# A change to a kernel

A Trainium2 kernel in Tile. Each change is traced through the code before it is run; then its result is given, and at the end why.

## The inputs

From the reference program:

~~~python
D_MODEL = 1024
BATCH = 1
SEQ = 1024
DEPTH = 1
CTX_LEN = 256
GRID_W = 64
RET_HEADS = 4
RET_DK = 128
RET_DV = 128
RET_QK = RET_HEADS * RET_DK
RET_V = RET_HEADS * RET_DV
DIFF_HEADS = 4
DIFF_HD = 64
DIFF_DV = 2 * DIFF_HD
DIFF_QK = DIFF_HEADS * 2 * DIFF_HD
DIFF_V = DIFF_HEADS * DIFF_DV
MIX_WIDTH = RET_V + DIFF_V
IN_COLS = 2 * RET_QK + 2 * RET_V + 2 * DIFF_QK + DIFF_V
D_FF = 2816
CONV_WIDTH = 3
CHUNK = 128
Q_BLOCK = 128
ROPE_BASE = 10000.0
EPS = 1e-6
GN_EPS = 1e-5
N_MOD = 6
kernel_name = "hybrid_retention_diffattn_dit_layer"
_drawn_inputs = setup_inputs
def setup_inputs(seed: int = 0) -> dict:
    key = jax.random.key(seed)
    ks = jax.random.split(key, 20)
    f32 = jnp.float32
    D = D_MODEL
    a = 5.0 + jnp.arange(RET_HEADS, dtype=f32)
    base_logit = jnp.log(2.0 ** a - 1.0)
    return {
        "x": jax.random.normal(ks[0], (BATCH, SEQ, D), f32),
        "c": jax.random.normal(ks[1], (BATCH, D), f32),
        "ctx": jax.random.normal(ks[2], (BATCH, CTX_LEN, D), f32),
        "c_ctx": jax.random.normal(ks[3], (D,), f32),
        "w_mod": jax.random.normal(ks[4], (DEPTH, D, N_MOD * D), f32) * (0.5 * D ** -0.5),
        "b_mod": jax.random.normal(ks[5], (DEPTH, N_MOD * D), f32) * 0.02,
        "norm1_g": 1.0 + 0.02 * jax.random.normal(ks[6], (DEPTH, D), f32),
        "w_in": jax.random.normal(ks[7], (DEPTH, D, IN_COLS), f32) * D ** -0.5,
        "ret_decay_logit": base_logit[None, None, :] + 0.1 * jax.random.normal(ks[8], (DEPTH, 2, RET_HEADS), f32),
        "ret_gn_g": 1.0 + 0.02 * jax.random.normal(ks[9], (DEPTH, 2, RET_V), f32),
        "diff_lambda": 0.1 * jax.random.normal(ks[10], (DEPTH, 4, DIFF_HD), f32),
        "diff_subln_g": 1.0 + 0.02 * jax.random.normal(ks[11], (DEPTH, DIFF_V), f32),
        "w_out": jax.random.normal(ks[12], (DEPTH, MIX_WIDTH, D), f32) * MIX_WIDTH ** -0.5,
        "norm2_g": 1.0 + 0.02 * jax.random.normal(ks[13], (DEPTH, D), f32),
        "w_up": jax.random.normal(ks[14], (DEPTH, D, 2 * D_FF), f32) * D ** -0.5,
        "conv_w": jax.random.normal(ks[15], (DEPTH, CONV_WIDTH, 2 * D_FF), f32) * CONV_WIDTH ** -0.5,
        "conv_b": 0.02 * jax.random.normal(ks[16], (DEPTH, 2 * D_FF), f32),
        "w_down": jax.random.normal(ks[17], (DEPTH, D_FF, D), f32) * D_FF ** -0.5,
        "final_g": 1.0 + 0.02 * jax.random.normal(ks[18], (D,), f32),
    }
def setup_inputs(seed=0):
    import zlib
    import numpy as np
    out = dict(_drawn_inputs(seed))
    spreads = {}
    factors = {'norm1_g': 6.214,
     'ret_gn_g': 8.0,
     'diff_lambda': 5.072,
     'diff_subln_g': 8.0,
     'norm2_g': 8.0,
     'conv_b': 8.0,
     'final_g': 2.903}
    for name, (base, spread) in spreads.items():
        noise = np.random.default_rng([zlib.crc32(name.encode()), seed]).standard_normal(out[name].shape)
        drawn = base * np.exp(spread * noise) if base else spread * noise
        out[name] = __import__('jax').numpy.asarray(drawn.astype(out[name].dtype))
    for name, factor in factors.items():
        out[name] = (out[name] * factor).astype(out[name].dtype)
    return out
~~~

## The kernel

This version passes the check below. Parts that the changes do not touch are left out, as marked.

~~~python
import itertools
from contextlib import ExitStack, nullcontext
import concourse.bass as bass
import concourse.tile as tile
from concourse import mybir
from concourse._compat import with_exitstack
F32 = mybir.dt.float32
F32R = mybir.dt.float32r
BF16 = mybir.dt.bfloat16
AF = mybir.ActivationFunctionType
ALU = mybir.AluOpType
AX = mybir.AxisListType
# ... lines 13 to 16 left out
KD = D // P
L = 1024
NT = L // P
# ... lines 20 to 23 left out
H = 4
# ... lines 25 to 51 left out
TAIL = 2
# ... lines 53 to 57 left out
OPS = dict(S="scores", M="least", E="exp", R="ratio", C="combine", T="turn", K="turned", V="values", O="out", Q="square", f="rstd", n="norm", Y="final", h="high", l="low")
TAU = dict(S0=0.6383, M0=1.1607, E0=1.3358, S1=0.0000, M1=0.2496, E1=0.5394, R=1.5264, C=1.9075, T0=2.7282, K0=2.9894, T1=2.0034, K1=2.3845, T2=2.5020, K2=2.8031, V0=3.2166, V1=3.3979, V2=3.4379, O=3.5960, Q=3.7453, f=4.1465, n=4.3243, Y=4.9985, h=5.1177, l=5.1770)
FORCE = (mybir.EngineType.PE, mybir.EngineType.DVE, mybir.EngineType.Activation, mybir.EngineType.SP)
# ... lines 61 to 79 left out
):
# ... lines 81 to 100 left out
    def in_order(start, engines=FORCE, end=None):
        last = {}
        for ins in nc.cur_bb.bb.instructions[start:end]:
            if ins.engine not in engines:
                continue
            if ins.engine in last:
                tc.add_manual_dep(ins, last[ins.engine].name, mybir.DependencyInfo(mybir.DependencyClass.NoSync, mybir.DependencyReason.DATA), reason="order")
            last[ins.engine] = ins
    def passes(ps, lt, rt, first, last, more=False):
        lh, ll = lt
        rh, rl = rt
        mm(ps, lh, rh, start=first, stop=False, skip_group_check=more)
# ... lines 113 to 134 left out
    with ExitStack() as p1:
# ... lines 136 to 143 left out
        ps_a = psl.enter_context(tc.tile_pool(name="psa1", bufs=2, space=PSUM))
        pst = psx.enter_context(tc.tile_pool(name="pst1", bufs=3, space=PSUM))
# ... lines 146 to 191 left out
        def load_rope(kind, eng=nc.sync):
            rtab = rp.tile([P, 2, L], F32, name="rtab")
            eng.dma_start(out=rtab, in_=rope[:, kind])
            return rtab
        def load_kvg(h, g, nm, r0, n, bufs=3):
# ... lines 197 to 203 left out
        def state_step(dst, prev, pu, h, d):
            if prev is None:
                marks["last"] = nc.vector.tensor_copy(dst, pu).ins
            else:
                marks["last"] = nc.vector.scalar_tensor_tensor(out=dst, in0=prev, scalar=cd[:, d * H + h : d * H + h + 1], in1=pu, op0=ALU.mult, op1=ALU.add).ins
# ... lines 209 to 215 left out
        class Step:
# ... lines 217 to 225 left out
            def first_state(self):
# ... lines 227 to 231 left out
                for c in range(NTC):
                    dst = rt.tile([P, P], F32, name="Sf")
                    state_step(dst, prev, pu[:, c, :], self.h, 0)
                    prev = dst
# ... lines 236 to 264 left out
            def turn(self):
                pt = pst.tile([P, P], F32, name="pyt", tag="tr")
                n = len(nc.cur_bb.bb.instructions)
                nc.tensor.transpose(pt, self.y, ident)
                marks["pyt"] = nc.cur_bb.bb.instructions[n:]
                c = self.t % 2 * P
                o = (self.t % 4 - 1) * P
                if self.t >= 4:
                    if c == 0:
                        steps["out"] = rt.tile([P, 2, 2 * P], F32, name="yrf", tag="yr")
                    nc.scalar.copy(steps["out"][:, 0, c : c + P], pt)
# ... lines 276 to 281 left out
                nc.scalar.copy(hi, pt)
                nc.vector.tensor_tensor(out=lo, in0=pt, in1=r32(hi), op=ALU.subtract)
# ... lines 284 to 297 left out
        def states_after(seq, waiting, ask):
            kv = ahead = prev = Sb = None
            for h, c in seq + [(None, None)]:
# ... lines 301 to 306 left out
                if cur is not None:
# ... lines 308 to 314 left out
                    dst = rt.tile([P, P], F32, name="S0", tag="Sf") if cc == 1 else Sb[:, NT - 1 if cc == 0 else cc - 3, :]
                    state_step(dst, prev, pu, hc, 1)
                    prev = dst
# ... lines 318 to 355 left out
        def weight_blocks():
            shared = rp.tile([P, 2, 2, 512], F32, name="g1", tag="rtab")
            g1 = shared[:, 0]
            blocks = {}
            def behind(ins):
                tc.add_manual_dep(ins, marks["pn"].name, mybir.DependencyInfo(mybir.DependencyClass.Sync, mybir.DependencyReason.DATA), reason="later")
# ... lines 362 to 369 left out
            def kept(dst, o):
                nc.gpsimd.dma_start(out=dst, in_=o)
# ... lines 372 to 377 left out
            for c in range(4):
# ... lines 379 to 382 left out
                    load(2, 0, True)
                    load(2, 1, True)
                    yield
                    load(3, 0, True)
                    yield
                wa, wb = blocks[c, 0], blocks.get((c, 1))
                for half in range(2):
                    yield
                    gated(wa, half)
                    if c % 2 and not half:
                        load(c, 1)
                        wb = blocks[c, 1]
                yield
                t1 = er.tile([P, 512], F32, name="t1", tag=("xa", "xb")[c % 2])
                with tc.issue_after(marks["last"]):
                    nc.vector.tensor_tensor(out=t1, in0=wa[:, 1, :], in1=wa[:, 0, :], op=ALU.subtract)
                kept(t1_d[c], t1)
                for half in range(2):
                    yield
                    gated(wb, half)
                kept(w2_d[c], wb)
                yield
                nc.vector.tensor_tensor(out=wa[:, 1, :], in0=wb[:, 1, :], in1=wa[:, 1, :], op=ALU.subtract)
                kept(w13_d[c], wa)
        def natural(wget, lhs, tiles, finish):
            for t in tiles:
                pt = mm_tile("pn")
                for k in range(KD):
                    passes(pt, lhs(t, k), wget(k, 0, 512), k == 0, k == KD - 1)
                    tick()
                finish(t, pt)
        def store_to(dst, func=AF.Copy, scale=1.0, c0=0, center=False):
            def fin(t, pt):
                st = ev.tile([P, 4, P], F32, name="st", bufs=3)
                marks["pn"] = nc.scalar.activation(st.rearrange("p h e -> p (h e)"), pt, func, scale=scale).ins
                if center:
                    mu = ev.tile([P, 32], F32, name="mu")[:, 0:4]
                    nc.vector.tensor_reduce(out=mu, in_=st, axis=AX.X, op=ALU.add)
                    nc.vector.tensor_scalar(out=mu, in0=mu, scalar1=1.0 / P, scalar2=None, op0=ALU.mult)
                    nc.vector.tensor_tensor(out=st, in0=st, in1=mu.unsqueeze(2).to_broadcast([P, 4, P]), op=ALU.subtract)
                nc.sync.dma_start(out=dst(c0 + t), in_=st)
            return fin
        def context_decayed(t, pt):
            for d, row in enumerate((ROW_KF[1], ROW_KB)):
                st = ev.tile([P, 4, P], F32, name="st", bufs=3)
                nc.vector.scalar_tensor_tensor(out=st, in0=pt.rearrange("p (h e) -> p h e", e=P), scalar=RET_SCALE, in1=kd[:, :, d].unsqueeze(2).to_broadcast([P, H, P]), op0=ALU.mult, op1=ALU.mult)
                nc.sync.dma_start(out=kvg_d[0][:, :, row, t, :], in_=st)
        def decayed(xa, h, hf):
            o = er.tile([P, 4, 2, P], F32, name="xq", tag="xhl")
            for d in range(2):
                nc.gpsimd.tensor_tensor(out=o[:, :, d], in0=xa.rearrange("p (t l) -> p t l", l=P), in1=qd[:, h, d].unsqueeze(1).to_broadcast([P, 4, P]), op=ALU.mult)
            nc.sync.dma_start(out=rqk_d[h][:, 4 * hf : 4 * hf + 4, 2:4], in_=o)
        def split_store(src, dst):
            n = src.shape[-1]
            hl = er.tile([P, 2, 512], F32R, name="xhl")
# ... lines 438 to 452 stand in the diff
            if blk == 32:
                split_store(xa, dst[h][:, :, :, c0 : c0 + 512])
            else:
                newest["sp"] = nc.sync.dma_start(out=dst[h][:, 4 * hf : 4 * hf + 4, :], in_=xa.rearrange("p (t l) -> p t l", l=P)).ins
            return xa
        def natural_copy(xa, h, hf):
            pk = pst.tile([P, 4, P], F32, name="pk", tag="tr")
            for i in range(4):
                nc.tensor.transpose(pk[:, i, :], xa[:, i * P : (i + 1) * P], ident)
            for d, row in enumerate((ROW_KF[0], ROW_KB)):
                st = ev.tile([P, 4, P], F32, name="st", bufs=3)
                nc.scalar.activation(st, pk, AF.Copy, scale=kd[:, h, d : d + 1])
                for i in range(2):
                    nc.sync.dma_start(out=kvg_d[1 + 2 * hf + i][:, h, row], in_=st[:, 2 * i : 2 * i + 2, :])
        def transposed(wget, dst, rtab, blk, scale, col0, order, nat=False, also=None):
            todo = []
            for h, hf in order:
                pt = mm_tile("pl")
                for k in range(KD):
                    passes(pt, wget(k, h * P, (h + 1) * P), tuple(hT[a][hf][:, k, :] for a in range(2)), k == 0, k == KD - 1)
# ... lines 473 to 479 stand in the diff
                    todo.append((xa, h, hf))
            for late_one in todo:
                natural_copy(*late_one)
        maccs, newest = {}, {}
        def after(engine):
            return tc.issue_after(newest[engine]) if engine in newest else nullcontext()
        def modulations():
            n_steps = 4 * KD
            wms = {}
            def step_load(n):
                wms[n] = m2p.tile([P, D], F32, name="wm2", bufs=3)
                with after("sp"):
                    nc.sync.dma_start(out=wms[n], in_=w_mod2[n // KD, n % KD])
            done = None
            for n in range(2):
                step_load(n)
            for n in range(n_steps):
                i, k = divmod(n, KD)
                if k == 0:
                    maccs[i] = m2p.tile([P, D], F32, name="macc", bufs=2)
                    nc.gpsimd.memset(maccs[i], 0.0)
                    nc.sync.dma_start(out=maccs[i][0:1, :], in_=rows[:, R_BMOD + (2 + i) * D : R_BMOD + (3 + i) * D])
                if n + 2 < n_steps:
                    step_load(n + 2)
                with after("dve"):
                    nc.vector.scalar_tensor_tensor(out=maccs[i], in0=wms.pop(n), scalar=csil[:, k, 0:1], in1=maccs[i], op0=ALU.mult, op1=ALU.add)
                for _ in range(MOD_TICKS):
                    if done is not None and k > 0:
                        next(done, None)
                    yield
                if k == KD - 1:
                    done = modulated2(i)
            for _ in range(MOD_TICKS):
                yield
            yield from done
        def modulated2(i):
            acc = maccs.pop(i)
            if i in (0, 3):
                dst = g1_d if i == 0 else g2_d
                for n in range(2):
                    pg = pst.tile([P, 512], F32, name="pg", tag="tr")
                    mm(pg, ones, acc[:, n * 512 : (n + 1) * 512], start=True, stop=True)
                    st = ev.tile([P, 512], F32, name="st", bufs=3)
                    nc.scalar.copy(st, pg)
                    nc.sync.dma_start(out=dst[:, n * 512 : (n + 1) * 512], in_=st)
                    yield
            else:
                pg = pst.tile([P, KD, 2], F32, name="pg2", tag="tr")
                for d in range(KD):
                    mm(pg[:, d, :], acc[:, d * P : (d + 1) * P], ones[:, 0:2], start=True, stop=True)
                    yield
                if i == 1:
                    nc.vector.tensor_copy(m2[:, 0, :], pg[:, :, 0])
                else:
                    nc.vector.tensor_scalar(out=m2[:, 1, :], in0=pg[:, :, 0], scalar1=1.0, scalar2=None, op0=ALU.add)
                    nc.vector.tensor_tensor(out=m2[:, 1, :], in0=m2[:, 1, :], in1=cl[:, COL_N2 : COL_N2 + KD], op=ALU.mult)
        by_head = [(h, hf) for h in range(H) for hf in range(2)]
        m2c = p1.enter_context(ExitStack())
        with ExitStack() as p0:
# ... lines 539 to 580 left out
            def modulate(tiles, d, who, hi, lo):
                n = len(tiles) * P
                pt = pst.tile([P, 512], F32, name="pt", tag="tr")
                for i, t in enumerate(tiles):
                    nc.tensor.transpose(pt[:, i * P : (i + 1) * P], t[:, d * P : (d + 1) * P], ident)
                sh = mcol[:, d, 0, who : who + 1]
                a = mcol[:, d, 1, who : who + 1]
                marks["high"] = nc.scalar.activation(hi, pt[:, :n], AF.Identity, scale=a, bias=sh).ins
                tmp = xp.tile([P, 512], F32, name="tmp", bufs=2)
                marks["full"] = nc.vector.tensor_scalar(out=tmp[:, :n], in0=pt[:, :n], scalar1=a, scalar2=sh, op0=ALU.mult, op1=ALU.add).ins
# ... lines 591 to 636 left out
            start = len(nc.cur_bb.bb.instructions)
# ... lines 638 to 733 left out
            in_order(start)
            assert next(halves2, None) is None
            turned_high, turned_full = marks["high"], marks["full"]
# ... lines 737 to 740 left out
        er = p1.enter_context(tc.tile_pool(name="er", bufs=2, reuse_waits="tile"))
        rp = p1.enter_context(tc.tile_pool(name="rp", bufs=1, reuse_waits="tile"))
# ... lines 743 to 752 left out
        rtab = load_rope(1)
# ... lines 754 to 756 left out
        transposed(wg, dk_d, rtab, 32, 1.0, LC, by_head[:3])
        for h in range(H):
            pt = mm_tile("pc")
            for k in range(KD):
                passes(pt[:, :LC], wg(k, h * P, (h + 1) * P), tuple(cT[a][:, k, :] for a in range(2)), k == 0, k == KD - 1)
                if k % 2:
                    tick()
            split_store(pt[:, :LC], dk_d[h][:, :, :, 0:LC])
        transposed(wg, dk_d, rtab, 32, 1.0, LC, by_head[3:])
        wg = stream_block(6)
        natural(wg, ctx_lhs, range(NTC), store_to(dv_row))
        with tc.tile_pool(name="rc0", bufs=1) as r0:
# ... lines 769 to 772 left out
            for dst, c0, n in ((dec, K_REL, H * 2 * P), (qd, K_Q, H * 2 * P), (mk, K_M, 2 * P)):
                nc.sync.dma_start(out=dst, in_=consts[:, c0 : c0 + n].rearrange("p (h d l) -> p h d l", d=2, l=P) if dst is not mk else consts[:, c0 : c0 + n].rearrange("p (d l) -> p d l", d=2))
# ... lines 775 to 802 left out
            nc.scalar.activation(cd, lg, AF.Exp, scale=float(P))
            for h in range(H):
                for d in range(2):
                    l1 = lg[:, d * H + h : d * H + h + 1]
                    nc.scalar.activation(dec[:, h, d, :], dec[:, h, d, :], AF.Exp, scale=l1)
                    nc.vector.tensor_tensor(out=dec[:, h, d, :], in0=dec[:, h, d, :], in1=mk[:, d, :], op=ALU.mult)
                    nc.scalar.activation(qd[:, h, d, :], qd[:, h, d, :], AF.Exp, scale=l1)
                    nc.scalar.activation(kd[:, h, d : d + 1], kd[:, h, d : d + 1], AF.Exp, scale=l1)
        wg = stream_block(1)
        rtab = load_rope(0)
        natural(wg, ctx_lhs, range(NTC), context_decayed)
        transposed(wg, [q[:, :, 1] for q in rqk_d], rtab, 64, RET_SCALE, 0, by_head, True)
        wg = stream_block(0)
        transposed(wg, [q[:, :, 0] for q in rqk_d], rtab, 64, 1.0, 0, by_head, also=decayed)
# ... lines 817 to 823 left out
        rt = rtx.enter_context(tc.tile_pool(name="rt", bufs=2, side="right", reuse_waits="tile"))
# ... lines 825 to 835 left out
        with tc.issue_after(marks["raw"]):
            rtab = load_rope(1)
        transposed(wg, dq_d, rtab, 32, -DIFF_SCALE, 0, by_head[: -TAIL - 2])
        mm_tiles[0] = itertools.cycle([ps_a])
        transposed(wg, dq_d, rtab, 32, -DIFF_SCALE, 0, by_head[-TAIL - 2 : -TAIL])
# ... lines 841 to 844 left out
        def loads(name, bufs=1, **kw):
            return aload.enter_context(tc.tile_pool(name=name, bufs=bufs, side="right", reuse_waits="tile", **kw))
        aq0, ak0, av, aq1, al = (loads(*args) for args in (("aq0",), ("ak0",), ("av", 2), ("aq1",), ("al", 2)))
# ... lines 848 to 853 left out
        class Unit:
            def __init__(self, i):
# ... lines 856 to 860 left out
                self.pa, self.p, self.pt, self.aT = {}, {}, {}, None
# ... lines 862 to 869 left out
            def exp(self, m):
                self.p[m] = al.tile([P, LK], F32, name=f"p{m}")
                self.exp_ins = nc.scalar.activation(self.p[m], self.pa[m][:, :LK], AF.Exp, scale=-1.0, bias=self.mt[:, m : m + 1], accum_out=self.s[:, m : m + 1]).ins
# ... lines 873 to 878 left out
            def turn(self, g):
                self.pt[g] = psa.tile([P, 4, P], F32, name="pt", tag="s", bufs=2)
                for i in range(min(4, NKT - 4 * g)):
                    nc.tensor.transpose(self.pt[g][:, i, :], self.p[0][:, (4 * g + i) * P : (4 * g + i + 1) * P], ident)
            def turned(self, g):
# ... lines 884 to 886 left out
                nc.scalar.copy(self.aT[:, 4 * g : 4 * g + n, :], self.pt[g][:, :n, :])
# ... lines 888 to 904 left out
            def norm(self):
                nc.scalar.activation(self.o, self.o, AF.Copy, scale=self.ss)
# ... lines 907 to 910 left out
            def high(self):
                nc.scalar.activation(self.y, self.py, AF.Copy, scale=self.gain)
            def low(self):
                if self.qt == 3:
                    opb[self.h] = op_tile("b", self.h)
                    nc.scalar.copy(opb[self.h][:, 0, :], yraw("y12", self.h))
                    later.append(dict(out=opb[self.h][:, 1, :], in0=yraw("y12", self.h), in1=r32(opb[self.h][:, 0, :]), op=ALU.subtract))
                if self.qt == 7:
                    s2, y22, y12 = (yraw(n, self.h) for n in ("s2", "y22", "y12"))
                    later.append(dict(out=s2, in0=y22, in1=yraw("s3", self.h), op=ALU.subtract))
                    later.append(dict(out=y12, in0=y12, in1=s2, op=ALU.subtract))
# ... lines 922 to 946 left out
                cur["v"] = av.tile([P, NKT, P], F32, name="va")
                nc.gpsimd.dma_start(out=cur["v"], in_=dv_d[:, h * P : (h + 1) * P].rearrange("(c p) e -> p c e", p=P))
            return dict(cur)
        warm = al.tile([P, 64], F32, name="warm", bufs=1)
        nc.scalar.activation(warm[:, 0:1], nlam, AF.Exp)
        fore = [load(i) for i in range(3)]
        for i in range(3):
            units[i] = Unit(i)
            vars(units[i]).update(fore[i])
        def begin(i, *todo):
            for op in todo:
                units[i].run(op)
                begun.add((i, op))
        class LastQueries:
            def __init__(self, h, hf):
                self.h, self.hf = h, hf
                self.pt = ps_a.tile([P, 512], F32, name="pl", tag="mm")
                self.xa = er.tile([P, 512], F32, name="xa")
                self.xb = er.tile([P, 512], F32, name="xb")
                self.cs, self.sn = (rtab[:, i, hf * 512 : (hf + 1) * 512] for i in range(2))
            def products(self, k0, k1):
                h = self.h
                for k in range(k0, k1):
                    passes(self.pt, wg(k, h * P, (h + 1) * P), tuple(hT[a][self.hf][:, k, :] for a in range(2)), k == 0, k == KD - 1)
            def swapped(self):
                for q in range(4):
                    nc.scalar.activation(self.xb[q * 32 : (q + 1) * 32, :], self.pt[(q ^ 1) * 32 : ((q ^ 1) + 1) * 32, :], AF.Copy, scale=-DIFF_SCALE)
            def cosine(self):
                nc.vector.scalar_tensor_tensor(out=self.xa, in0=self.pt, scalar=-DIFF_SCALE, in1=self.cs, op0=ALU.mult, op1=ALU.mult)
            def sine(self):
                nc.vector.tensor_tensor(out=self.xb, in0=self.xb, in1=self.sn, op=ALU.mult)
                nc.vector.tensor_tensor(out=self.xa, in0=self.xa, in1=self.xb, op=ALU.add)
            def high(self):
                self.hl = er.tile([P, 2, 512], F32R, name="xhl")
                nc.scalar.copy(self.hl[:, 0, :], self.xa)
            def low(self):
                nc.vector.tensor_tensor(out=self.hl[:, 1, :], in0=self.xa, in1=r32(self.hl[:, 0, :]), op=ALU.subtract)
            def store(self):
                c0 = self.hf * 512
                nc.sync.dma_start(out=dq_d[self.h][:, :, :, c0 : c0 + 512].rearrange("m p a l -> (m p) a l"), in_=r32(self.hl))
            def copied(self):
                nc.scalar.activation(self.xa, self.pt, AF.Copy, scale=-DIFF_SCALE)
            def swapped_by_dma(self):
                for q in range(4):
                    nc.sync.dma_start(out=self.xb[q * 32 : (q + 1) * 32, :], in_=self.xa[(q ^ 1) * 32 : ((q ^ 1) + 1) * 32, :])
            def rotated(self):
                self.hl = er.tile([P, 2, 512], F32R, name="xhl")
                hi, lo = (self.hl[:, i, :] for i in range(2))
                return [
                    nc.vector.tensor_tensor(out=self.xa, in0=self.xa, in1=self.cs, op=ALU.mult).ins,
                    nc.vector.tensor_tensor(out=self.xb, in0=self.xb, in1=self.sn, op=ALU.mult).ins,
                    nc.vector.tensor_tensor(out=self.xa, in0=self.xa, in1=self.xb, op=ALU.add).ins,
                    nc.scalar.copy(hi, self.xa).ins,
                    nc.vector.tensor_tensor(out=lo, in0=self.xa, in1=r32(hi), op=ALU.subtract).ins,
                ]
# ... lines 1002 to 1036 stand in the diff
    opp = ctx_y.enter_context(tc.tile_pool(name="opp", bufs=1, reuse_waits="tile"))
    wrS = ExitStack()
    wrp = wrS.enter_context(tc.tile_pool(name="wrp", bufs=7, reuse_waits="tile"))
    def op_tile(tag, k, name=None):
        return opp.tile([P, 2, 512], F32R, name=name or f"op{tag}{k}", tag=f"{tag}{k}")
    def op_tiles(tag, name):
        return [op_tile(tag, k, f"{name}{k}") for k in range(4)]
    PLACES = dict(s2=0, s3=2, y12=4, y22=6)
    raw_tiles = {}
    def yraw(n, k):
        key = n, k // 2
        if key not in raw_tiles:
            raw_tiles[key] = opp.tile([P, 2, 512], F32, name=f"{n}{k // 2}", tag=f"r{PLACES[n] + k // 2}")
        return raw_tiles[key][:, k % 2, :]
    opb, later = {}, []
    u_ops, v_ops, a_ops = {}, {}, {}
    def first_weights():
        srcs = [(u_ops, "u", c, w13_d[c][:, 0, :]) for c in range(4)] + [(v_ops, "v", c, w2_d[c][:, 0, :]) for c in range(4)]
        raws = []
        for i in range(len(srcs) + 3):
            k = i // 2
            if i < len(srcs):
                if i % 4 == 0:
                    yraw("s3", k)
                    nc.gpsimd.dma_start(out=raw_tiles["s3", k // 2], in_=yr_d[1][:, k : k + 2])
                if i % 2 == 0:
                    a_ops[k] = op_tile("a", k, "y11o")
                    nc.gpsimd.dma_start(out=a_ops[k], in_=yr_d[0][:, k])
                raws.append(wrp.tile([P, 512], F32, name="woraw"))
                nc.gpsimd.dma_start(out=raws[i], in_=srcs[i][3])
            if i >= 4 and i % 2 == 0:
                s3 = yraw("s3", k - 2)
                for a in range(2):
                    part = r32(a_ops[k - 2][:, a, :])
                    later.append(dict(out=s3, in0=(part, s3)[a], in1=(s3, part)[a], op=(ALU.subtract, ALU.add)[a]))
            if i >= 3:
                ops, tag, c, _ = srcs[i - 3]
                o = ops[c] = op_tile(tag, c)
                nc.scalar.copy(o[:, 0, :], raws[i - 3])
                later.append(dict(out=o[:, 1, :], in0=raws[i - 3], in1=r32(o[:, 0, :]), op=ALU.subtract))
            yield
    def next_op():
        if later:
            nc.gpsimd.tensor_tensor(**later.pop(0))
    prep = first_weights()
    with ExitStack() as p2:
        gap = p2.enter_context(tc.tile_pool(name="gap", bufs=1, reuse_waits="tile")).tile([P, GAP], F32, name="gap")
        at = p2.enter_context(tc.tile_pool(name="at", bufs=2, reuse_waits="tile"))
        psa = p2.enter_context(tc.tile_pool(name="psa", bufs=1, space=PSUM, reuse_waits="tile"))
        start = len(nc.cur_bb.bb.instructions)
        order = sorted(TAU.items(), key=lambda it: it[1] % 1.0)
        emitted = {}
        for n in range(n_units + 8):
            if 2 < n < n_units:
                units[n] = Unit(n)
                vars(units[n]).update(fore[n])
            for op, t in order:
                u = n - int(t)
                if 0 <= u < n_units and (u, op) not in begun:
                    emitted[u, op] = len(nc.cur_bb.bb.instructions)
                    units[u].run(op)
                if op == "f" and 8 <= n < n_units + 4:
                    next(prep, None)
                    with tc.issue_after(units[u].pool_ins.ins):
                        for _ in range(1 + (n > 18)):
                            next_op()
            if n == 5:
                first_aT.close()
                ak.append(loads("ak1"))
            if n + 3 < n_units:
                with tc.issue_after(units[n - 5].pool_ins.ins) if n >= 5 else nullcontext():
                    fore.append(load(n + 3))
        in_order(start)
        def between(first, ins, then):
            first, then = (nc.cur_bb.bb.instructions[emitted[k]] for k in (first, then))
# ... lines 1112 to 1118 stand in the diff
    while later:
        next_op()
    aload.close()
    wrS.close()
    ctx_r = ctx.enter_context(ExitStack())
    wst = ctx_r.enter_context(tc.tile_pool(name="wst", bufs=2, side="right"))
    wop = ctx_r.enter_context(tc.tile_pool(name="wop", bufs=6, side="right"))
    def split_op(src):
        hi = wop.tile([P, 4, P], F32R, name="whi")
        lo = wop.tile([P, 4, P], F32R, name="wlo")
        nc.scalar.copy(hi, src)
        nc.vector.tensor_tensor(out=lo, in0=src, in1=r32(hi), op=ALU.subtract)
        return hi, lo
    def raw_load(name, src, pool=None):
        o = (pool or wst).tile([P, KD, P], F32, name=name)
        nc.sync.dma_start(out=o, in_=src)
        return o
    def product(ps, op, tt, first):
        hi, lo = op
        for k in range(4):
            passes(ps, (hi[:, k, :], lo[:, k, :]), (tt[k][:, 0, :], tt[k][:, 1, :]), first and k == 0, k == 3, not first)
            tick()
    rawp = ExitStack()
    x1hp = rawp.enter_context(tc.tile_pool(name="x1h", bufs=1, side="right"))
    rwp = rawp.enter_context(tc.tile_pool(name="rwp", bufs=1, side="right"))
    x1lS = ExitStack()
    x1lp = x1lS.enter_context(tc.tile_pool(name="x1l", bufs=1, side="right"))
    xo = x1lS.enter_context(tc.tile_pool(name="xo", bufs=1, side="right"))
    x1 = [(x1lp if t < 4 else x1hp).tile([P, D], F32, name=f"x1_{t}") for t in range(NT)]
    raw0 = rwp.tile([P, KD, 512], F32, name="raw0")
    sm2 = rwp.tile([P, 64], F32, name="sm2")
    def x1_load(ts):
        for t in ts:
            nc.sync.dma_start(out=x1[t], in_=x[t * P : (t + 1) * P, :])
    C = 512
    left, right = slice(0, C), slice(C, D)
    def squared(t, c):
        nc.sync.dma_start(out=x1_d[t][:, c], in_=x1[t][:, c])
        sq = xo.tile([P, 512], BF16, name="sq2", bufs=2)
        first = c == (left if t < 4 else right)
        col = sm2[:, t : t + 1] if first else sm2[:, NT + t : NT + t + 1]
        nc.scalar.activation(sq, x1[t][:, c], AF.Square, scale=float(D) ** -0.5, accum_out=col)
        if first:
            nc.vector.tensor_scalar(out=col, in0=col, scalar1=EPS, scalar2=None, op0=ALU.add)
    def norm2(t):
        squared(t, right if t < 4 else left)
        rs = sm2[:, t : t + 1]
        nc.vector.tensor_tensor(out=rs, in0=rs, in1=sm2[:, NT + t : NT + t + 1], op=ALU.add)
        nc.gpsimd.tensor_tensor(out=rs, in0=rs, in1=mhalf[:, :1], op=ALU.pow)
        src = x1[t]
        if t >= 4:
            x1[t] = opp.tile([P, D], F32, name=f"xs{t}", tag=f"w{t - 4}")
        return nc.vector.tensor_scalar(out=x1[t], in0=src, scalar1=rs, scalar2=None, op0=ALU.mult).ins
    def turned(hf, d, raw, on_act):
        pt = turn_tile[0]()
        for i in range(4):
            nc.tensor.transpose(pt[:, i * P : (i + 1) * P], x1[4 * hf + i][:, d * P : (d + 1) * P], ident)
        if on_act:
            nc.scalar.activation(raw, pt, AF.Identity, scale=m2[:, 1, d : d + 1], bias=m2[:, 0, d : d + 1])
        else:
            nc.vector.tensor_scalar(out=raw, in0=pt, scalar1=m2[:, 1, d : d + 1], scalar2=m2[:, 0, d : d + 1], op0=ALU.mult, op1=ALU.add)
# ... lines 1180 to 1197 left out
    with ExitStack() as p3:
        psr = p3.enter_context(tc.tile_pool(name="psr", bufs=1, space=PSUM, side="right", reuse_waits="tile"))
        pso = p3.enter_context(tc.tile_pool(name="pso", bufs=1, space=PSUM, reuse_waits="tile"))
        def others(name):
            return [(psr if r < 2 else pso).tile([P, C], F32, name=f"{name}{r}", tag=f"o{r}") for r in range(4)]
        def out_product(ps, r, y, w, first):
            rs = slice(r * P, (r + 1) * P)
            for k in range(4):
                passes(ps, (y[k][:, 0, rs], y[k][:, 1, rs]), (w[k][:, 0, :], w[k][:, 1, :]), first and k == 0, k == 3, not first)
# ... lines 1207 to 1212 left out
        def c_ops(n):
            o = [wst.tile([P, 2, C], F32R, name=n, tag=("wra", "wrb")[k % 2]) for k in range(4)]
# ... lines 1215 to 1217 left out
        def raw_sums(n, tag):
            o = [wop.tile([P, C], F32, name=n, tag=tag) for _ in range(4)]
# ... lines 1220 to 1227 left out
        for r in range(2):
            psr.tile([P, C], F32, name="spare", tag=f"o{r}")
        w22raw, t1raw = raw_sums("w22", "whi"), raw_sums("t1", "wlo")
        x1_load(range(4))
        t2raw = [wop.tile([P, C], F32, name="t2", tag=("whi", "wlo")[k % 2]) for k in range(4)]
        for k in range(4):
            nc.vector.tensor_tensor(out=t2raw[k], in0=w22raw[k], in1=t1raw[k], op=ALU.subtract)
        chain = [psr.tile([P, C], F32, name=f"oc{r}", tag=f"c{r}") for r in (3, 0, 1, 2)]
# ... lines 1236 to 1286 left out
        for r in (3, 0, 1, 2):
            out_product(chain[r], r, y22o, t4o, False)
            added = to_x1(4 + r, left, chain[r])
            if r != 3:
                tc.add_manual_dep(scaled, added.name, mybir.DependencyInfo(mybir.DependencyClass.NoSync, mybir.DependencyReason.DATA), reason="order")
# ... lines 1292 to 1295 left out
        ordered = len(nc.cur_bb.bb.instructions)
# ... lines 1297 to 1304 left out
    pst = pstS.enter_context(tc.tile_pool(name="pst3", bufs=2, space=PSUM, side="right", reuse_waits="tile"))
# ... lines 1306 to 1349 left out
        return (next(bank_cycle) if pool is None else pool).tile([P, 512], F32, name=name, tag="bank")
# ... lines 1351 to 1369 left out
    chain, second, first, fifth, third = {}, {}, {}, {}, {}
    ops = [combined(j) for j in range(NSUM)]
    for ins in nc.cur_bb.bb.instructions[ordered:]:
        if ins.engine == mybir.EngineType.Pool:
            tc.add_manual_dep(ins, last_scaled.name, mybir.DependencyInfo(mybir.DependencyClass.Sync, mybir.DependencyReason.DATA), reason="later")
    split_ahead = []
    beside(turned1(), 0.5, -2.5)
    for j in range(NPRE):
# ... lines 1378 to 1381 left out
        if j < 2:
            split_ahead += [split_op(ops[i][("p5", "p3")[j]]) for i in range(NSUM)]
            first[j] = first_sum(chain[j], second[j])
# ... lines 1385 to 1398 left out
    with ExitStack() as p4:
# ... lines 1400 to 1402 left out
        def conv_middle(u, idx):
            t = up.tile([P, L], F32, name="tconv", bufs=4)
            nc.scalar.activation(t, u, AF.Identity, scale=conv_tap(1, idx), bias=cl[:, COL_CB + idx : COL_CB + idx + 1])
# ... lines 1406 to 1412 left out
        held = {}
# ... lines 1414 to 1430 left out
        class Block:
            def __init__(self, j):
# ... lines 1433 to 1437 left out
                if j in first:
                    self.ua, self.third, self.fifth = first[j], third[j], fifth[j]
# ... lines 1440 to 1446 left out
            def begin(self):
                j = self.j
                if j >= NPRE:
                    self.chain, second[j] = bank("chain"), bank("second")
                    product(self.chain, self.op("p1"), B11, True)
                    product(second[j], self.op("p2"), B21, True)
                if j not in first:
                    self.ua = first_sum(self.chain, second[j])
                self.ub = up.tile([P, L], F32, name="ub")
# ... lines 1456 to 1469 left out
            def seventh_out(self):
                copied = nc.scalar.copy(self.ub[:, 512:], self.chain).ins
                return copied, nc.vector.tensor_tensor(out=self.ub[:, 512:], in0=self.fifth, in1=self.ub[:, 512:], op=ALU.add).ins
# ... lines 1473 to 1476 left out
            def middle(self, other):
                self.sixth()
                copied = self.sixth_out()
                if self.j == 3:
                    with tc.issue_after(copied):
# ... lines 1482 to 1484 left out
                with tc.issue_after(copied) if self.j < 6 else nullcontext():
# ... lines 1486 to 1493 left out
                copied, added = self.seventh_out()
                if late:
                    with tc.issue_after(copied):
# ... lines 1497 to 1499 left out
            def end(self):
# ... lines 1501 to 1521 left out
        start = len(nc.cur_bb.bb.instructions)
        b0, b1 = Block(0), Block(1)
        b0.begin()
        b1.begin()
# ... lines 1526 to 1567 left out
        in_order(start, FORCE[:3])
        last, blk = b2, b3
        for j in range(3, NF):
            if j + 1 < NF:
                raws.append(up_load(j + 1))
            if j > 3:
                blk = Block(j)
            blk.begin()
            last.end()
            if j > 3:
                last.left()
            blk.middle(last)
            last = blk
        last.end()
# ... lines 1582 to 1586 left out
        def step(pd, a, b, first, last, more=False, ts=range(4)):
            for t in ts:
                passes(pd[t], tuple(g[:, t * P : (t + 1) * P] for g in a), b, first, last, more)
        c1 = [bank(f"c1_{t}", psB if t < 2 else psC) for t in range(4)]
        c2 = [bank(f"c2_{t}", psA) for t in range(4)]
        for m in range(2):
            pa = flat(raw_load("wra", a_d[0][m].rearrange("p c (a b) -> p (c a) b", b=P)))
            pb = wst.tile([P, KD, P], F32, name="wrb")
            for r in range(2):
                nc.sync.dma_start(out=pb[:, 4 * r : 4 * r + 4, :], in_=w_down[2 * m + r][:, :C].rearrange("p (a b) -> p a b", b=P))
            pb = flat(pb)
            for i, cc in enumerate((c1, c2)):
                step(cc, split1(pa[:, i * C : (i + 1) * C]), split1(pb[:, i * C : (i + 1) * C]), m == 0, False)
# ... lines 1600 to 1606 left out
    with ExitStack() as p5:
# ... lines 1608 to 1610 left out
        slots = itertools.cycle(("wra", "wrb"))
        def a_pair(i, m, n=2, alone=False):
# ... lines 1613 to 1615 left out
            raw = flat(raw)[:, : n * C]
            if alone:
                return [split1(raw[:, c * C : (c + 1) * C]) for c in range(n)]
            o = dop.tile([P, 2, 2 * C], F32R, name="ghl")
            nc.scalar.copy(o[:, 0, : n * C], raw)
            nc.vector.tensor_tensor(out=o[:, 1, : n * C], in0=raw, in1=r32(o[:, 0, : n * C]), op=ALU.subtract)
            return [tuple(o[:, a, c * C : (c + 1) * C] for a in range(2)) for c in range(n)]
        def less(o, a, b):
            nc.vector.tensor_tensor(out=o, in0=a, in1=b, op=ALU.subtract)
        def resident(dtype):
            return wres.tile([P, C], dtype, name="W", bufs=4 * M)
# ... lines 1627 to 1629 left out
        for m in range(2, M + 2):
            m %= M
            for r, c in ((0, 0), (1, 0), (0, 1), (1, 1)):
                W[m, r, c] = resident(F32)
                nc.sync.dma_start(out=W[m, r, c], in_=w_down[2 * m + r][:, c * C : (c + 1) * C])
# ... lines 1635 to 1649 left out
        halves = [slice(0, C), slice(C, D)]
# ... lines 1651 to 1653 left out
        def add_to(pd, r, c):
            for t in range(4):
                dst = acc[4 * r + t][:, halves[c]]
                nc.vector.tensor_tensor(out=dst, in0=pd[t], in1=dst, op=ALU.add)
        def x1_half(t, c):
            xt = fin.tile([P, C], F32, name="x1t", bufs=4)
            nc.sync.dma_start(out=xt, in_=x1_d[t][:, halves[c]])
            return xt
        def gated(t, c, src=None, xt=None):
            if xt is None:
                xt = x1_half(t, c)
            dst = acc[t][:, halves[c]]
            nc.vector.tensor_tensor(out=dst, in0=dst if src is None else src, in1=g2bc[:, halves[c]], op=ALU.mult)
            nc.vector.tensor_tensor(out=dst, in0=dst, in1=xt, op=ALU.add)
        def squared(t, c):
            jk = fin.tile([P, C], BF16, name="jk", bufs=2)
# ... lines 1670 to 1712 left out
        start = len(nc.cur_bb.bb.instructions)
        def times_gate(src):
            o = fin.tile([P, C], F32, name="gtd", bufs=4)
            nc.vector.tensor_tensor(out=o, in0=src, in1=g2bc[:, C:], op=ALU.mult)
            return o
        def right_half(t, o):
            dst = acc[t][:, C:]
            nc.vector.tensor_tensor(out=dst, in0=o, in1=dst, op=ALU.add)
            squared(t, 1)
        def gained(r):
            dst = acc[r][:, C:]
            nc.vector.tensor_tensor(out=dst, in0=dst, in1=fg[:, C:], op=ALU.mult)
        products = [times_gate(pd) for pd in c1]
        def rows_first(m):
            if m == 0:
                for t in range(4):
                    right_half(4 + t, products[t])
# ... lines 1730 to 1743 left out
        def finished(r):
            nc.scalar.activation(acc[r][:, C:], acc[r][:, C:], AF.Copy, scale=sm4[:, r, 0:1])
            (nc.scalar if r == 7 else nc.sync).dma_start(out=out[r * P : (r + 1) * P, C:], in_=acc[r][:, C:])
            scaled(r, 0, C)
# ... lines 1748 to 1756 left out
        in_order(start)
def shape_constants():
# ... lines 1759 to 1771 left out
    for kind, hd in ((0, 128), (1, 64)):
# ... lines 1773 to 1775 left out
        cs, sn = np.cos(ang).astype(f).T, np.sin(ang).astype(f).T
        reps = P // hd
        rope[:, kind, 0] = np.concatenate([cs, cs] * reps, axis=0)
        rope[:, kind, 1] = np.concatenate([-sn, sn] * reps, axis=0)
# ... lines 1780 to 1822 left out
~~~

## The check

Each version is built for the chip and then run in the instruction-level simulator with its race detector on. The run must end, and the outputs must be finite and agree with the reference within bounds. A version can fail by a data race, a semaphore race, a deadlock, NaN or inf, wrong values, a read of memory that it has not written, or a refusal by the build. The simulator fills memory that was never written with NaN and refuses most reads of bytes that still belong to an earlier tile. Tile gives a tile its slot at its first write; tiles of one tag take their slots in the order in which the code first writes them, while other ready work may be reordered; a deadlock over slots is found when the kernel is built.

## Change 1, to the kernel above

~~~diff
--- before.py
+++ after.py
@@ -438,15 +438,20 @@
             nc.scalar.copy(hl[:, 0, :n], src)
             nc.vector.tensor_tensor(out=hl[:, 1, :n], in0=src, in1=r32(hl[:, 0, :n]), op=ALU.subtract)
             newest["sp"] = nc.sync.dma_start(out=dst.rearrange("m p a l -> (m p) a l"), in_=r32(hl[:, :, :n])).ins
-        def rotated(pt, dst, rtab, blk, scale, col0, h, hf):
+        def rotated(pt, dst, rtab, blk, scale, col0, h, hf, cosine_first=False):
             xa = er.tile([P, 512], F32, name="xa")
             xb = er.tile([P, 512], F32, name="xb")
+            cs = rtab[:, 0, hf * 512 : (hf + 1) * 512]
+            sn = rtab[:, 1, hf * 512 : (hf + 1) * 512]
+            def cosine():
+                nc.vector.scalar_tensor_tensor(out=xa, in0=pt, scalar=scale, in1=cs, op0=ALU.mult, op1=ALU.mult)
+            if cosine_first:
+                cosine()
             for q in range(P // blk):
                 o = (q ^ 1) * blk
                 nc.scalar.activation(xb[q * blk : (q + 1) * blk, :], pt[o : o + blk, :], AF.Copy, scale=scale)
-            cs = rtab[:, 0, hf * 512 : (hf + 1) * 512]
-            sn = rtab[:, 1, hf * 512 : (hf + 1) * 512]
-            nc.vector.scalar_tensor_tensor(out=xa, in0=pt, scalar=scale, in1=cs, op0=ALU.mult, op1=ALU.mult)
+            if not cosine_first:
+                cosine()
             nc.vector.tensor_tensor(out=xb, in0=xb, in1=sn, op=ALU.mult)
             newest["dve"] = nc.vector.tensor_tensor(out=xa, in0=xa, in1=xb, op=ALU.add).ins
             c0 = col0 + hf * 512
@@ -473,7 +478,7 @@
                     tick()
                     if len(todo) == 2 and k == 1:
                         natural_copy(*todo.pop(0))
-                xa = rotated(pt, dst, rtab, blk, scale, col0, h, hf)
+                xa = rotated(pt, dst, rtab, blk, scale, col0, h, hf, (h, hf) == by_head[-TAIL - 1] and blk == 32 and not col0)
                 if also:
                     also(xa, h, hf)
                 if nat:
@@ -1002,35 +1007,38 @@
         begun = set()
         start = len(nc.cur_bb.bb.instructions)
         qa, qb = [LastQueries(*by_head[i]) for i in (-2, -1)]
-        begin(0, "S1", "M1", "E1")
+        begin(0, "S1", "M1")
         qa.products(0, 2)
         for ins in marks["pyt"]:
             tc.add_manual_dep(ins, nc.cur_bb.bb.instructions[-1].name, mybir.DependencyInfo(mybir.DependencyClass.NoSync, mybir.DependencyReason.DATA), reason="order")
-        qa.products(2, 4)
-        begin(0, "S0", "M0")
-        qa.products(4, KD)
+        qa.products(2, 3)
+        begin(0, "E1", "S0", "M0")
+        qa.products(3, 4)
+        begin(1, "S1")
         begin(0, "E0")
-        qa.cosine()
-        qa.swapped()
+        begin(1, "M1", "E1")
         begin(0, "R", "C")
+        qa.products(4, 6)
+        begin(1, "S0", "M0")
+        qa.products(6, KD)
+        qa.copied()
+        begin(1, "E0")
+        qa.swapped_by_dma()
+        begin(2, "S1")
         qb.products(0, 2)
-        begin(1, "S1", "M1")
-        qa.sine()
-        begin(1, "E1")
-        qa.high()
+        begin(2, "M1")
+        begin(1, "R", "C")
+        begin(2, "E1", "S0")
         qb.products(2, 4)
-        begin(1, "S0", "M0")
-        qa.low()
+        begin(2, "M0", "E0")
+        rotation = qa.rotated()
         qa.store()
-        begin(1, "E0")
-        qb.products(4, 6)
-        begin(2, "S1", "M1")
-        qb.products(6, KD)
+        qb.products(4, KD)
         qb.copied()
-        begin(2, "E1", "S0")
-        in_order(start, FORCE[:3])
         qb.swapped_by_dma()
+        end = len(nc.cur_bb.bb.instructions)
         rotation = qb.rotated()
+        in_order(start, FORCE[:3], end)
         qb.store()
         psl.close()
     ctx_y = ctx.enter_context(ExitStack())
@@ -1112,7 +1120,9 @@
             assert first.engine == ins[0].engine == then.engine
             for one, two in zip([first, *ins], [*ins, then]):
                 tc.add_manual_dep(two, one.name, mybir.DependencyInfo(mybir.DependencyClass.NoSync, mybir.DependencyReason.DATA), reason="order")
-        between((2, "M0"), rotation[:2], (3, "M1"))
+        between((3, "M1"), rotation[1:2], (2, "R"))
+        first = nc.cur_bb.bb.instructions[emitted[3, "M1"]]
+        tc.add_manual_dep(first, rotation[0].name, mybir.DependencyInfo(mybir.DependencyClass.NoSync, mybir.DependencyReason.DATA), reason="order")
         between((3, "C"), rotation[2:3], (1, "f"))
         between((2, "K0"), rotation[3:4], (1, "n"))
         between((5, "M1"), rotation[4:], (4, "R"))
~~~

### Trace

1. The diff, in order.
 - `rotated` gains `cosine_first`. It moves the DVE multiply that reads PSUM `pt` ahead of the ACT copies into `xb`, and moves the `cs`/`sn` slices up.
 - `transposed` passes a condition true for `by_head[-3]` with `blk == 32` and `col0 == 0`.
 - The prologue is re-sequenced. Unit 2 now also runs `M0`, `E0`, and unit 1 runs `R`, `C`. `qa` uses `copied`, `swapped_by_dma`, `rotated` instead of `swapped`/`cosine`/`sine`. `qb.copied` comes after `E0` of unit 2.
 - `in_order` gets an `end`.
 - The `between` for `rotation[0]`, `rotation[1]` is re-anchored. Tags touched include `xa`, `xb`, `xhl`, `mm` (ps_a), `p0`, `p1`, and the score banks.

2. `rotated`. `cs` and `sn` are defined before `cosine()` runs. The multiply takes one PSUM input (`pt`) and one SBUF input (`cs`), which is legal. It writes `xa`; the ACT copies write `xb`. Both only read `pt`, and Tile orders two engines on one bank. No value changes.

3. The condition. The `dk_d` calls pass `col0 = LC`, so `not col0` is false there. The retention calls use `blk` 64. Only the `dq_d` call with `by_head[-TAIL - 2 : -TAIL]`, entries -4 and -3, reaches it, once. Timing only.

4. `qa` values. `copied` writes `xa = -DIFF_SCALE * pt`, the DMA swaps 32-row groups into `xb` with the same `q ^ 1`, and `rotated` does `xa*cs + xb*sn` and splits it. The old path had the same factor on both terms. `xb` is filled over all four groups before `sn` multiplies it. `hl` is made in `rotated`, and `qa.store()` follows. The list it returns for `qa` is overwritten by `qb`'s, which is the one used later. The values hold.

5. Anchors. `emitted` only receives operations outside `begun`, so `(2,"M0")` would no longer exist; the diff removes that use. `(3,"M1")` is emitted at n=3, phase 0.2496; `(2,"R")` at n=3, phase 0.5264. In `rotation[0]` -> `(3,M1)` -> `rotation[1]` -> `(2,R)`, `(3,M1)` before `(2,R)` agrees with code order; `rotation[1]` comes earlier in code than `(3,M1)` and is moved behind it. `(3,"C")` falls at n=4, `(1,"f")` at n=5; `(2,"K0")` at n=4, `(1,"n")` at n=5; `(5,"M1")` precedes `(4,"R")` at n=5. No missing key and no cycle among these alone.

6. `in_order(start, FORCE[:3], end)` chains PE, DVE and ACT up to `end`, leaving out `qb.rotated()`, whose places are given by `between` and, for `rotation[0]`, by its own `add_manual_dep`. The ACT chain is now 0.E1, 0.E0, 1.E1, `qa.copied`, 1.E0, 2.E1, 2.E0, `qa`'s high copy, `qb.copied`, apart from any ACT work in unseen methods. So `qb.copied` cannot be placed before 2.E0.

7. Can 2.E0 be placed? `exp` allocates `self.p[m] = al.tile([P, LK], F32, name=f"p{m}")`, and `al` comes from `("al", 2)`: two slots for `p0`. First writes go 0.E0 slot 0, 1.E0 slot 1, 2.E0 slot 0 again. Unit 0's `p0` must have been released by then. Its readers include `turn`: `nc.tensor.transpose(..., self.p[0][:, ...], ident)`. The body of `combine` is left out. `turn` reading `p[0]` after the combination fits a result written in place, though a new tile there is not excluded.

8. Where are unit 0's turns? None is in a `begin`. The main loop emits them at n=2: T1 (2.0034), T2 (2.5020), T0 (2.7282). The steady schedule has E0 at 1.3358, so unit 2's falls at 3.3358, after unit 0's last turn at 2.7282. The two slots just suffice there. The old prologue stopped unit 2 at `E1`, `S0` and left `M0`, `E0` to the loop. The new prologue puts 2.E0 ahead of those turns in code, so 2.E0 waits on 0.T1, 0.T2 and 0.T0.

9. Is that only a delay? The two `in_order` sections are separate chains, so PE may place T1 while ACT stands before 2.E0; being later in code does not itself block it. The test is what the turns need. They write `psa.tile(..., tag="s", bufs=2)`, two one-bank slots in a pool opened after `psl.close()`, with `reuse_waits="tile"`. Its banks were held by earlier tiles and each is obtained only when that tile is released.

10. Bank count. The LK = 256 + 1024 floats of scores are 5120 bytes, which need three 2 KiB banks; two maps take six, and `ps_a` with its two `mm` tiles (`qa.pt`, `qb.pt`) takes the other two of eight. The two `s` banks therefore most naturally lie on `ps_a`'s, freed by `psl.close()`. T1 takes one and T2 may take the other, since `bufs=2`. `qb.pt` is released after its last reader, `qb.copied`.

11. Chain: `qb.copied` follows 2.E0 by the ACT order; 2.E0 waits for `p0` slot 0; that waits for 0.T2 (and T0); a turn waits for `qb.pt`'s bank; that waits for `qb.copied`. This closes. If an `s` bank lay on the score bank read by 2.E0, the same circle would arise more directly. It opens if both `s` banks lie on tiles freed earlier, such as `qa.pt` or the map-1 scores. The pool lines for the scores are left out, so the placement is inferred.

12. Old order for comparison: ACT had 1.E0, then `qb.copied`, then 2.E1. 2.E1 needs `p1` slot 0, released by 0.C, which was already begun. No instruction that the prologue's `in_order` chained needed a turn, so `qb.pt` was freed independently.

13. Remaining places. 2.E1 in the new order follows 0.C, so `p1` is free. Score reuse: 1.S1 follows 0.E1, 1.S0 follows 0.E0, 2.S1 follows 1.E1, 2.S0 follows 1.E0, all earlier in the ACT chain. The `pyt` edge still points at the last of `qa.products(0, 2)`. `xhl` has two slots for `qa` and `qb`. SBUF does not grow.

14. Weighing. Arithmetic, anchors and operand rules hold. The main fault is 2.E0 pulled ahead of unit 0's turns with two `p0` slots and `qb.copied` chained behind it. With the `s` banks on `qb.pt`, the builder should find a slot deadlock. The doubt lies in the unseen `combine` and the PSUM placement. The forecast is a deadlock.

Verdict before the run: it deadlocks (chance of passing: 36 in 100).

### Result

The version deadlocked.

~~~text
DeadlockException: Deadlock detected!
Tile p0_4769 (needed by I-4770, InstActivation from kernel.py::877) is waiting for a slot of tag 'p0' (without tag= or offset=, a tile's tag is its name) of pool 'al' (bufs=2); all of that tag's slots are held by p0_4699, p0_4729.
If the tiles on a line above must be live at the same time, raise bufs= for their tag or give some of them another tag.
  line 1829, in kernel: with tile.TileContext(nc) as tc:
~~~

## Trying a fix

Steps 7, 8 and 11 found this: `p0_4769`, written by I-4770, is unit 2's `E0`; `p0_4699` and `p0_4729` are units 0's and 1's. The repair must return only this `E0` to the loop; another slot would cost SBUF.

~~~diff
--- before.py
+++ after.py
@@ -1031,5 +1031,5 @@
         begin(2, "E1", "S0")
         qb.products(2, 4)
-        begin(2, "M0", "E0")
+        begin(2, "M0")
         rotation = qa.rotated()
         qa.store()
~~~

Unit 2's `E0` now falls in the loop at n=3, phase 0.3358, after unit 0's three turns at n=2, so a `p0` slot can come free. `qb.copied` then waits in the ACT order only for work that needs no turn. Unit 3's `S0` still follows this `E0`. No tile is added. The remaining risk is a circle or a race hidden behind the first fault, in the DMA swaps or the new anchors; the old prologue also left this `E0` to the loop. Chance of passing: 85 in 100.

The patched version passed the check.

The run confirms that unit 2's `E0` in the loop ends the deadlock; the patched version was not run on a chip. The patch cures the fault and gives up the early 2.`E0`, a small part of the change. The run does not confirm the bank placement of step 11, which is inferred. "The repair must return only this `E0`" is too strong: the message itself also offers to "raise bufs=".

## Why change 1 failed

The rule, from the text of the check and the message: a tile gets its slot at its first write, from the `bufs` slots of its tag. With two slots, a third first write therefore waits for the last use of an earlier tile, and that use must not depend on anything ordered behind the write. Before the change the first write of unit 2's `p0` stood in the main loop, at 3.3358, behind unit 0's last turn at 2.7282, so two slots sufficed.

On a chip. The build stops while the instructions are being ordered, so no program exists and nothing reaches a chip.

The trace in hindsight. Steps 7 and 8 decided it: the third `p0` write with two slots, and unit 0's turns only at n=2. Step 6 adds that `qb.copied` is chained behind 2.E0; that a turn waits for `qb.copied` is step 11's inference.

The result bears out step 7's slot count. The bank placement of steps 10 and 11 is inferred, and neither the message nor the passing run confirms it. A wait through `er` space under a later `aT` is also possible; the lines that would decide it are left out. The in-place `combine` of step 7 was a guess. The anchors and `qa` values of steps 4 and 5 stand unchanged in the patched version, which passes.

To carry over. When an operation is pulled from a pipelined loop into a prologue with a forced engine order, count its tile tag's first writes against `bufs`. If they exceed it, check that the last use of the tile whose slot is to come free needs nothing that waits for the new write.
